# A change to a kernel

A Trainium2 kernel in raw Bass for eight cores. Each change is traced through the code before it is run; then its result is given, and at the end why.

## The inputs

From the reference program:

~~~python
D_MODEL = 1024
BATCH = 8
SEQ = 2048
DEPTH = 4
FOX_HEAD_DIM = 64
FOX_WIDTH = D_MODEL // 2
N_FOX_HEADS = FOX_WIDTH // FOX_HEAD_DIM
CONV_WIDTH = D_MODEL // 2
CONV_KERNEL = 3
N_MEM_HEADS = 4
MEM_HEAD_DIM = 128
MEM_WIDTH = N_MEM_HEADS * MEM_HEAD_DIM
MEM_TOKENS = 256
D_FF = -(-(8 * D_MODEL) // (3 * 256)) * 256
Q_BLOCK = 128
EPS = 1e-6
IN_SPLITS = (FOX_WIDTH, FOX_WIDTH, FOX_WIDTH, N_FOX_HEADS, CONV_WIDTH, CONV_WIDTH, CONV_WIDTH, D_MODEL, D_MODEL)
IN_WIDTH = sum(IN_SPLITS)
kernel_name = "fox_shortconv_gated_hybrid"
def setup_inputs(seed: int = 0) -> dict:
    key = jax.random.key(seed)
    ks = jax.random.split(key, 24)
    L, D = DEPTH, D_MODEL
    def w(k, shape, fan_in):
        return jax.random.normal(k, shape, jnp.float32) * (fan_in ** -0.5)
    def gain(k, shape):
        return 1.0 + 0.05 * jax.random.normal(k, shape, jnp.float32)
    return {
        "x": jax.random.normal(ks[0], (BATCH, SEQ, D), jnp.float32),
        "mem": jax.random.normal(ks[1], (BATCH, MEM_TOKENS, D), jnp.float32),
        "norm_mix": gain(ks[2], (L, D)),
        "w_in": w(ks[3], (L, D, IN_WIDTH), D),
        "b_f": 2.0 + 0.5 * jax.random.normal(ks[4], (L, N_FOX_HEADS), jnp.float32),
        "q_gain": gain(ks[5], (L, FOX_HEAD_DIM)),
        "k_gain": gain(ks[6], (L, FOX_HEAD_DIM)),
        "conv_w": w(ks[7], (L, CONV_KERNEL, CONV_WIDTH), CONV_KERNEL),
        "w_up_a": w(ks[8], (L, FOX_WIDTH, D), FOX_WIDTH),
        "w_up_b": w(ks[9], (L, CONV_WIDTH, D), CONV_WIDTH),
        "w_o": w(ks[10], (L, D, D), 2 * D),
        "norm_mem_q": gain(ks[11], (L, D)),
        "norm_mem_kv": gain(ks[12], (L, D)),
        "w_cq": w(ks[13], (L, D, MEM_WIDTH), D),
        "w_ckv": w(ks[14], (L, D, 2 * MEM_WIDTH), D),
        "cq_gain": gain(ks[15], (L, MEM_HEAD_DIM)),
        "ck_gain": gain(ks[16], (L, MEM_HEAD_DIM)),
        "w_co": w(ks[17], (L, MEM_WIDTH, D), MEM_WIDTH),
        "norm_ffn": gain(ks[18], (L, D)),
        "w_gu": w(ks[19], (L, D, 2 * D_FF), D),
        "w_down": w(ks[20], (L, D_FF, D), D_FF),
    }
~~~

## The kernel

This version passes the check below. Parts that the changes do not touch are left out, as marked.

~~~python
import numpy as np
import ml_dtypes
from contextlib import ExitStack
from dataclasses import dataclass
import concourse.bass as bass
import concourse.mybir as mybir
from concourse.bass_utils import run_bass_kernel_spmd
F32 = mybir.dt.float32
BF16 = mybir.dt.bfloat16
AF = mybir.ActivationFunctionType
ALU = mybir.AluOpType
D = 1024
T = 2048
DEPTH = 4
NB = 8
MEMT = 256
DFF = 2816
EPS = 1e-6
PV_GMIX, PV_GMQ, PV_GMKV, PV_GFFN = 0, 32, 64, 96
PV_QG, PV_KG, PV_CQG, PV_CKG = 128, 132, 136, 140
PV_CONV = 144
PV_BF = 192
PV_N = 196
PARTS = ((0, 11), (11, 11))
NW = 9
PANELS = {"qkv": (4, 3072, 3), "conv": (4, 3072, 3), "gate": (8, 3072, 3), "wo": (4, 2048, 2), "cq": (2, 2048, 2),
          "ck": (2, 2048, 2), "cv": (2, 2048, 2), "co": (2, 2048, 2), "gu": (22, 2048, 2), "down": (8, 2816, 3)}
def _host_consts():
    cb = np.zeros((128, 516), np.float32)
    cb[:64, :64] = 1.0 / 64
    cb[64:128, 64:128] = 1.0 / 64
    cb[:, 128:256] = 1.0 / 128
    cb[:, 256:384] = 1.0 / 1024
    cb[:, 384:512] = 1.0
    for g in range(4):
        for pr in range(4):
            for t in range(3):
                cb[32 * g + 3 * (2 * pr + g % 2) + t, 512 + pr] = -1.0
    return cb.astype(ml_dtypes.bfloat16)
# ... lines 40 to 57 left out
def _rows(w, kc):
    return w.reshape(DEPTH, kc, 128, w.shape[2]).transpose(0, 2, 1, 3)
# ... lines 60 to 63 left out
    def cols(w, starts, n):
        return np.concatenate([w[..., s:s + n] for s in starts], axis=-1).reshape(DEPTH, 128, -1)
# ... lines 66 to 81 left out
class Points:
    def __init__(self, nc, es):
        self.nc, self.es = nc, es
        self.sems, self.n, self.count_at = {}, {}, {}
    def mark(self, name, *key, by=1):
        if name not in self.sems:
            self.sems[name] = self.es.enter_context(self.nc.semaphore("s_" + name))
        self.n[name] = self.n.get(name, 0) + by
        self.count_at[(name,) + key] = self.n[name]
        return self.sems[name], by
    def restart(self):
        self.n = {}
class Inst:
    def then_inc(self, sem, by):
        return self
class Counting:
    def op(self, *args, **kw):
        return Inst()
# ... lines 100 to 102 left out
    def __init__(self, e, points):
        self.e, self.points, self.counting, self.come = e, points, isinstance(e, Counting), {}
    def wait_ge(self, name, *key):
        if self.counting:
            return
        v = self.points.count_at[(name,) + key]
        if self.come.get(name, 0) < v:
            self.e.wait_ge(self.points.sems[name], v)
            self.come[name] = v
    def free(self, place):
        for point in place[1]:
            self.wait_ge(*point)
        return place[0]
class Ring:
    def __init__(self, places, freed=None):
        self.places, self.i, self.freed = places, 0, {} if freed is None else freed
    def take(self, *free_at):
        p = self.places[self.i % len(self.places)]
        self.i += 1
        parts = p if isinstance(p, tuple) else (p,)
        before = []
        for q in parts:
            before += [point for point in self.freed.get(q, ()) if point not in before]
            self.freed[q] = free_at
        return parts[0], before
# ... lines 128 to 134 left out
    def __init__(self, add, order):
        self.add, self.order, self.next = add, order, 0
        self.busy, self.free_at = [False] * NW, [None] * NW
        self.cursor, self.at, self.used = 0, {}, []
# ... lines 139 to 154 left out
    def need(self, l, what, *a):
        key = (l, what) + a
        if key not in self.used:
            self.used.append(key)
        if not self.order:
            return 0
        assert key in self.at, ("no place for a panel before its use", key, self.busy, self.order[self.next])
        return self.at[key]
    def release(self, point, l, what, *a):
        if not self.order:
            return
        s = self.at.pop((l, what) + a)
        for q in range(s, s + PANELS[what][2]):
            self.busy[q], self.free_at[q] = False, point
        self.pump()
def plan(order=()):
    out = []
    bank_free = {}
    def add(kind, l, a, **res):
        out.append(Unit(kind, l, a, res))
    W = Weights(add, order)
    b8 = Ring(list(range(8)), bank_free)
# ... lines 177 to 180 left out
    xy = Ring([6, 7], bank_free)
    pj = [b8]
    obank, dbank = Ring([4], bank_free), Ring([5], bank_free)
    tiles = {}
    tmp, tr, tg, ty = Ring([0, 1, 2, 3], tiles), Ring([0, 1], tiles), Ring([2], tiles), Ring([3], tiles)
    sq, pt, psum, xb, raw = Ring([0, 1]), Ring([0, 1, 2, 3]), Ring([0, 1]), Ring([0, 1]), Ring([0, 1])
    def norm_a(l, w, tb):
        add("norm_a", l, (w, tb), p=[pt.take(("pe_nst", l, w, tb)) for _ in range(4)])
    def norm_b(l, w, tb, banks):
        add("norm_b", l, (w, tb), B=banks.take(("act_rl", l, w, tb)), t=tmp.take(("dve_u", l, w, tb, 7)))
    def f(l, tb):
        add("f", l, (tb,), B=pj[0].take(("act_fe", l, tb)), t=tmp.take(("dve_scan", l, tb)), c=tmp.take(("dve_ct", l, tb)),
            s=[psum.take((f"sp_ct{tb}", l)) for _ in range(2)])
    uses = {}
    def used_qkv(l, pr, point):
        uses[(l, pr)] = uses.get((l, pr), 0) + 1
        if uses[(l, pr)] == 12:
            W.release(point, l, "qkv", pr)
    def qk_a(l, pr, tb, which):
        add("qk_a", l, (pr, tb, which), w=W.need(l, "qkv", pr), B=pj[0].take(("dve_raw", l, pr, tb, which)),
            q=sq.take(("pe_qst", l, pr, tb, which)), x=raw.take(("dve_qk", l, pr, tb, which)))
        used_qkv(l, pr, ("pe_qk", l, pr, tb, which))
    def qk_b(l, pr, tb, which):
        add("qk_b", l, (pr, tb, which), B=pj[0].take(("act_qrsl", l, pr, tb, which)),
            t=tr.take(("dve_qk", l, pr, tb, which)))
    def v(l, pr, g):
        add("v", l, (pr, g), w=W.need(l, "qkv", pr), B=pj[0].take(("dve_v", l, pr, g)))
        used_qkv(l, pr, ("pe_v", l, pr, g))
    gs = {}
    def conv(l, c, tb, n):
        w = W.need(l, "conv", c)
        if n == 0:
            gs[0] = tg.take(("dve_cz", l, c, tb))
            add("conv", l, (c, tb, n), w=w, B=pj[0].take(("act_cc", l, c, tb)), g=gs[0])
        elif n == 1:
            gs[1], x = ty.take(("dve_cout", l, c, tb)), xb.take()[0]
            add("conv", l, (c, tb, n), w=w, B=pj[0].take(("dve_cz", l, c, tb)), g=gs[0], y=gs[1], x=(x, 1 - x))
        else:
            add("conv", l, (c, tb, n), w=w, B=pj[0].take(("dve_cout", l, c, tb)), y=gs[1])
            if tb == 3:
                W.release(("pe_conv", l, c, 3, 2), l, "conv", c)
    def score(l, pr, j, ii):
        add("score", l, (pr, j, ii), B=[spair.take(("act_exp", l, pr, j, ii, n)) for n in range(2)],
            p=[pt.take(("pe_sum" if ii >= 2 * j else "pe_pv", l, pr, j, ii), *([("dve_ps", l, pr, j, ii)] if j or ii else []))
               for _ in range(2)])
    def exp1(l, pr, j, ii):
        add("exp1", l, (pr, j, ii), s=psum.take(("pe_sum", l, pr, j, ii)) if j or ii else None)
    ob = {}
    def pv(l, pr, j, ii):
        if ii == 0:
            ob[0], ob[1] = obank.take(("dve_fin", l, pr, j)), dbank.take(("act_finl", l, pr, j))
        add("pv", l, (pr, j, ii), B=ob[0])
    def sums(l, pr, j, ii):
        add("sum", l, (pr, j, ii), B=ob[1])
    def fin(l, pr, j):
        add("fin", l, (pr, j), t=tr.take(("dve_fin", l, pr, j)))
    def proj(l, o, m, tb, w, banks):
        add("out", l, (o, m, tb), w=w, B=banks.take(("dve_res", l, o, m, tb)))
    def wo(l, tb):
        for m in range(8):
            proj(l, 0, m, tb, W.need(l, "wo", m // 2, tb // 2), b6)
            if tb % 2 == 1 and m % 2 == 1:
                W.release(("pe_out", l, 0, m, tb), l, "wo", m // 2, tb // 2)
    def co(l, tb, m0, m1):
        for m in range(m0, m1):
            proj(l, 1, m, tb, W.need(l, "co", m // 4, tb // 2), b6)
            if tb % 2 == 1 and m % 4 == 3:
                W.release(("pe_out", l, 1, m, tb), l, "co", m // 4, tb // 2)
    def down(l, part, tbs, again):
        for mp in range(4):
            w = W.need(l, "down", part * 4 + mp, again)
            for m in (2 * mp, 2 * mp + 1):
                for tb in tbs:
                    proj(l, 2 + part, m, tb, w, b8)
            W.release(("pe_out", l, 2 + part, m, tb), l, "down", part * 4 + mp, again)
            yield
    def ffn(l, c, tb, again, last):
        add("ffn", l, (c, tb), w=W.need(l, "gu", c, again), Bg=b8.take(("act_silu", l, c, tb)),
            Bu=b8.take(("dve_act", l, c, tb)), t=tmp.take(("dve_act", l, c, tb)))
        if last:
            W.release(("pe_ffn", l, c, tb), l, "gu", c, again)
# ... lines 262 to 279 left out
    def cqs(l, half):
        for n in range(half * 8, half * 8 + 9):
            if n < half * 8 + 8:
                h = n % 4
                add("mq1", l, (n,), w=W.need(l, "cq", h // 2, half), B=b6.take(("dve_mq", l, n)), q=sq.take(("pe_mqst", l, n)))
                if n % 8 == 5 or n % 8 == 7:
                    W.release(("pe_mq", l, n), l, "cq", h // 2, half)
            if n > half * 8:
                add("mq2", l, (n - 1,), B=b6.take(("act_mql", l, n - 1)), t=tmp.take(("dve_mq", l, n - 1)))
    def mq3(l, n):
        add("mq3", l, (n,), B=mpair.take(("act_mexp", l, n)), p=pt.take(("pe_mo", l, n)), s=psum.take(("pe_mo", l, n)))
    def mq4(l, n):
        add("mq4", l, (n,), Bo=b6.take(("dve_mo", l, n)), Bd=b6.take(("act_dnl", l, n)), t=tmp.take(("dve_mo", l, n)))
    def steps(l, half, others):
        for n in range(half * 8, half * 8 + 9):
            if n < half * 8 + 8:
                mq3(l, n)
            next(others, None)
            if n > half * 8:
                mq4(l, n - 1)
        for _ in others:
            pass
    def run(pieces, n=1):
        for _ in range(n):
            next(pieces, None)
    W.pump()
    for tb in range(4):
        add("xload", 0, (tb,))
    for l in range(DEPTH):
        add("first", l, ())
        def qkv(pr, tb):
            for w in (0, 1):
                qk_a(l, pr, tb, w)
            v(l, pr, tb)
            for w in (0, 1):
                qk_b(l, pr, tb, w)
        def convs(c, tb):
            for n in range(3):
                conv(l, c, tb, n)
        if l == 0:
            norm_a(l, 0, 0)
            norm_b(l, 0, 0, b8)
            f(l, 0)
            qkv(0, 0)
            norm_a(l, 0, 1)
            convs(0, 0)
            norm_b(l, 0, 1, b8)
            f(l, 1)
            qkv(0, 1)
            norm_a(l, 0, 2)
            convs(0, 1)
            norm_b(l, 0, 2, b8)
            norm_a(l, 0, 3)
        else:
            qkv(0, 0)
            f(l, 0)
            norm_b(l, 0, 2, b8)
            norm_a(l, 0, 3)
            qkv(0, 1)
            f(l, 1)
            convs(0, 0)
            convs(0, 1)
        norm_b(l, 0, 3, b8)
        qkv(0, 2)
        f(l, 2)
        qkv(0, 3)
        f(l, 3)
        pj[0] = xy
        rest = [(c, tb, n) for c in range(4) for tb in range(4) for n in range(3)][6:]
        def pieces(pr):
            for n in range(20):
                tb, d = n // 5, n % 5
                if pr == 3 or d > 2:
                    if rest:
                        conv(l, *rest.pop(0))
                    if pr < 3 and d == 3:
                        qk_b(l, pr + 1, tb, 1)
                elif d == 1:
                    v(l, pr + 1, tb)
                    qk_b(l, pr + 1, tb, 0)
                else:
                    qk_a(l, pr + 1, tb, d // 2)
                yield
        late, unsummed = [], []
        def values():
            pr, j, ii = late.pop(0)
            pv(l, pr, j, ii)
            unsummed.append((pr, j, ii))
            while len(unsummed) > (0 if ii >= 2 * j else 1):
                sums(l, *unsummed.pop(0))
            if ii == 2 * j + 1:
                fin(l, pr, j)
        for pr in range(4):
# ... lines 373 to 382 left out
        pj[0] = b8
        def gates_of(half):
            for m in range(8):
                w = W.need(l, "gate", m, half)
                for tb in (2 * half, 2 * half + 1):
                    add("gate", l, (m, tb), w=w, Bga=b6.take(("act_ga", l, m, tb)), Bua=b6.take(("dve_ma", l, m, tb)),
                        Bgb=b6.take(("act_gb", l, m, tb)), Bub=b6.take(("dve_mb", l, m, tb)),
                        ta=tmp.take(("dve_merge", l, m, tb)), tb=tmp.take(("dve_merge", l, m, tb)))
                    if tb % 2 == 1:
                        W.release(("pe_ub", l, m, tb), l, "gate", m, half)
                    yield
        kv = memkv(l)
        for n, _ in enumerate(gates_of(0)):
            if n >= 2:
                run(kv)
        for _ in kv:
# ... lines 399 to 409 left out
        def pairs(g):
            for n, _ in enumerate(g):
                if n % 3 != 1:
                    yield
# ... lines 414 to 425 left out
        def chunks(cs, tbs, again):
            for c in cs:
                for tb in tbs:
                    ffn6(l, c, tb, again, tb == tbs[-1])
                    yield
        def ffn6(l, c, tb, again, last):
            add("ffn", l, (c, tb), w=W.need(l, "gu", c, again), Bg=b6.take(("act_silu", l, c, tb)),
                Bu=b6.take(("dve_act", l, c, tb)), t=tmp.take(("dve_act", l, c, tb)))
            if last:
                W.release(("pe_ffn", l, c, tb), l, "gu", c, again)
# ... lines 436 to 439 left out
        def some(g, n):
            for _ in range(n):
                next(g)
                yield
# ... lines 444 to 451 left out
        for _ in e:
# ... lines 453 to 459 left out
        for _ in down(l, 0, (0, 1, 2, 3), 0):
# ... lines 461 to 464 left out
        for _ in down(l, 1, (0, 1), 0):
# ... lines 466 to 474 left out
        for _ in d:
# ... lines 476 to 481 left out
def build():
    nc = bass.Bass("TRN2", target_bir_lowering=False)
    x_d = nc.dram_tensor("x", [4, 128, 8, 512], F32, kind="ExternalInput").ap()
    mem_d = nc.dram_tensor("mem", [128, 8 * MEMT], F32, kind="ExternalInput").ap()
    cbf_d = nc.dram_tensor("cbf", [128, 516], BF16, kind="ExternalInput").ap()
    pv_d = nc.dram_tensor("pvec", [128, PV_N], F32, kind="ExternalInput").ap()
    wf_d = nc.dram_tensor("wf", [128, DEPTH * 64], F32, kind="ExternalInput").ap()
    W = {n: nc.dram_tensor(n, [DEPTH, k, 128, c], F32, kind="ExternalInput").ap() for n, (k, c, _) in PANELS.items()}
    out_d = nc.dram_tensor("out", [8, 4, 128, 512], F32, kind="ExternalOutput").ap()
    ct_d = nc.dram_tensor("ct", [DEPTH, 8, 3, T], BF16).ap()
    with ExitStack() as es:
        def sb(name, shape, dt):
            return es.enter_context(nc.sbuf_tensor(name, shape, dt))
        hT = sb("hT", [128, 8, T], F32)
        uT = sb("uT", [128, 8, T], BF16)
        KV = sb("KV", [128, 24576], BF16)
        WS = sb("WS", [128, NW * 1024], BF16)
        tmp = sb("tmp", [128, 4, 512], F32)
        PT = sb("PT", [128, 4, 2, 512], BF16)
        PS = sb("PS", [128, 2, 2, 512], BF16)
        sq = sb("sq", [128, 2, 512], BF16)
        L = sb("L", [128, 4, 8, 128], BF16)
        R = sb("R", [128, T], BF16)
        XB = sb("XB", [128, 2, 514], F32)
        raw = sb("raw", [128, 2, 512], F32)
# ... lines 507 to 512 left out
        ps = es.enter_context(nc.psum_tensor("ps", [128, 8, 512], F32))
        BD64, ONES128, ONESD, ONE1 = (cbf[:, 128 * i:128 * i + 128] for i in range(4))
        K = [KV[:, s * 2048:(s + 1) * 2048] for s in range(2)]
        V = [KV[:, 4096 + s * 2048:4096 + (s + 1) * 2048].rearrange("p (i c) -> p i c", c=128) for s in range(2)]
        MERGED = KV[:, 0:8192].rearrange("p (c t) -> p c t", c=8)
        QA = KV[:, 8192:16384].rearrange("p (c t) -> p c t", c=4)
        COUT = KV[:, 16384:24576].rearrange("p (c t) -> p c t", c=4)
        ACTT = KV[:, 0:22528].rearrange("p (c t) -> p c t", c=11)
        XBf = XB[:, :, :].rearrange("p a b -> p (a b)").bitcast(BF16)
        KMT = XBf[:, 0:1024].rearrange("p (h t) -> p h t", h=4)
        VM = XBf[:, 1024:2048].rearrange("p (i c) -> p i c", i=2)
        MRAW = PT[:, :, :, :].rearrange("p a b c -> p (a b c)").bitcast(F32).rearrange("p (k t) -> p k t", k=8)
        MEMNT = PS[:, :, :, :].rearrange("p a b c -> p (a b c)").rearrange("p (k t) -> p k t", k=8)
        ct3 = PS[:, :, :, :].rearrange("p a b c -> p (a b) c")
        def pcol(c):
            return pv[:, c:c + 1]
        def tbs(tb):
            return slice(tb * 512, (tb + 1) * 512)
        def panel(w, cols, off, kc, n):
            return WS[:, w * 1024:w * 1024 + cols].rearrange("p (k n) -> p k n", k=kc)[:, :, off:off + n]
        pts = Points(nc, es)
        mark = pts.mark
        units = plan()
        loads, qbank = {}, {}
        LAST = (3, 3, 7)
        def tensor_program(pe):
            def proj(b, wv, rhs, nk, u_of, *done):
                for k in range(nk):
                    if u_of is not None:
                        pe.wait_ge("dve_u", *u_of, k)
                    i = pe.e.matmul(ps[:, b, :], lhsT=wv[:, k, :], rhs=rhs(k), start=k == 0, stop=k == nk - 1)
                i.then_inc(*mark(*done))
            def loaded(w):
                pe.wait_ge(f"dma_w{w}", *loads[w])
            for u in units:
# ... lines 548 to 550 left out
                elif k == "norm_b":
                    w, tb = a
                    b = pe.free(r["B"])
                    for n in range(4):
                        pe.wait_ge("dve_nsum", l, w, tb, n // 2)
                        i = pe.e.matmul(ps[:, b, :], lhsT=ONESD, rhs=PT[:, normp[(l, w, tb)][n // 2 * 2], n % 2, :], start=n == 0,
                                        stop=n == 3)
                    i.then_inc(*mark("pe_nst", l, w, tb))
                elif k == "f":
                    tb, = a
                    b = pe.free(r["B"])
                    pe.wait_ge("dma_wf")
                    for c in range(8):
                        pe.wait_ge("dve_u", l, 0, tb, c)
                        i = pe.e.matmul(ps[0:8, b, :], lhsT=wf[:, l, c, :], rhs=uT[:, c, tbs(tb)], start=c == 0, stop=c == 7)
                    i.then_inc(*mark("pe_f", l, tb))
# ... lines 567 to 757 left out
        def scalar_program(act):
            def fn(out, in_, func, *done, **kw):
                act.e.activation(out=out, in_=in_, func=func, **kw).then_inc(*mark(*done))
            def rsqrt(t, b, n, *name):
                fn(t, ps[:, b, 0:n], AF.Ln, name[0] + "l", *name[1:], bias=pv2[:, 12:13], scale=1.0)
                act.wait_ge(name[0] + "l", *name[1:])
                fn(t, t, AF.Exp, name[0], *name[1:], scale=-0.5)
            act.wait_ge("dve_pv2")
            for u in units:
                k, l, a, r = u.kind, u.l, u.a, u.r
                if k == "norm_a":
                    w, tb = a
                    normp[(l,) + a] = [p[0] for p in r["p"]]
                    for q in range(4):
# ... lines 772 to 775 left out
                            act.wait_ge("dve_res", l - 1, 3, 2 * q + 1, tb)
                        else:
                            act.wait_ge("dve_res", l, w - 1, 2 * q + 1, tb)
                        fn(PT[:, p, :, :], hT[:, 2 * q:2 * q + 2, tbs(tb)], AF.Square, "act_nsq", l, w, tb, q)
                elif k == "norm_b":
                    w, tb = a
                    t = act.free(r["t"])
                    act.wait_ge("pe_nst", l, w, tb)
                    rsqrt(tmp[:, t, :], r["B"][0], 512, "act_r", l, w, tb)
                elif k == "f":
# ... lines 786 to 788 left out
                    fn(t, ps[0:8, r["B"][0], :], AF.Exp, "act_fe", l, tb, bias=pv2[0:8, 8 + l:9 + l], scale=-1.0)
                    act.wait_ge("act_fe", l, tb)
                    fn(t, t, AF.Ln, "act_fl", l, tb, bias=pv2[0:8, 13:14], scale=1.0)
                elif k == "qk_a":
# ... lines 793 to 885 left out
        def vector_program(dve):
# ... lines 887 to 896 left out
            for u in units:
                k, l, a, r = u.kind, u.l, u.a, u.r
                if k == "norm_a":
                    w, tb = a
                    p = [q[0] for q in r["p"]]
                    for n in range(2):
                        dve.wait_ge("act_nsq", l, w, tb, 2 * n + 1)
                        dve.e.tensor_tensor(out=PT[:, p[2 * n], :, :], in0=PT[:, p[2 * n], :, :], in1=PT[:, p[2 * n + 1], :, :],
                                            op=ALU.add).then_inc(*mark("dve_nsum", l, w, tb, n))
                elif k == "norm_b":
                    w, tb = a
                    base = (PV_GMIX, PV_GMQ, PV_GFFN)[w] + l * 8
                    if w == 0 and l:
# ... lines 910 to 912 left out
                    elif w == 2:
                        dve.wait_ge("pe_mq", l, tb * 4 + 3)
                    dve.wait_ge("act_r", l, w, tb)
                    for c in range(8):
                        dve.e.scalar_tensor_tensor(out=uT[:, c, tbs(tb)], in0=hT[:, c, tbs(tb)], scalar=pcol(base + c),
                                                   in1=tmp[:, r["t"][0], :], op0=ALU.mult, op1=ALU.mult
                                                   ).then_inc(*mark("dve_u", l, w, tb, c))
                elif k == "f":
                    tb, = a
                    t, c = tmp[0:8, r["t"][0], :], tmp[0:8, dve.free(r["c"]), :]
                    dve.wait_ge("act_fl", l, tb)
                    if tb:
                        dve.wait_ge("dve_carry", l, tb - 1)
                    dve.e.tensor_tensor_scan(out=c, data0=t, data1=t, initial=0.0 if tb == 0 else sm[0:8, tb - 1:tb],
                                             op0=ALU.add, op1=ALU.max).then_inc(*mark("dve_scan", l, tb))
                    dve.wait_ge("dve_scan", l, tb)
                    if tb < 3:
                        dve.e.tensor_copy(out=sm[0:8, tb:tb + 1], in_=c[:, 511:512]).then_inc(*mark("dve_carry", l, tb))
                        dve.wait_ge("dve_carry", l, tb)
                    for s in r["s"]:
                        dve.free(s)
                    for n in range(3):
                        dve.e.tensor_copy(out=ct3[0:8, n, :], in_=c).then_inc(
                            *(mark("dve_ct", l, tb) if n == 2 else mark("dve_ctn", l, tb, n)))
                        if n < 2:
                            dve.wait_ge("dve_ctn", l, tb, n)
                            dve.e.tensor_tensor(out=c, in0=c, in1=ct3[0:8, n, :], op=ALU.subtract).then_inc(*mark("dve_cf", l, tb, n))
                            dve.wait_ge("dve_cf", l, tb, n)
                elif k == "qk_a":
                    rtile[(l,) + a] = dve.free(r["x"])
                    dve.wait_ge("pe_qk", l, *a)
                    dve.e.tensor_copy(out=raw[:, r["x"][0], :], in_=ps[:, r["B"][0], :]).then_inc(*mark("dve_raw", l, *a))
                elif k == "qk_b":
                    pr, tb, which = a
                    if l:
                        dve.wait_ge("pe_out", l - 1, 3, 7, 3)
                    if which == 1 and pr > 1:
                        dve.wait_ge("pe_s", l, pr - 2, 3, 7, 1)
                    dst = QA[:, pr, tbs(tb)] if which == 0 else K[pr % 2][:, tbs(tb)]
                    dve.wait_ge("act_qrs", l, *a)
# ... lines 953 to 956 left out
                elif k == "v":
                    pr, g = a
                    if l:
                        dve.wait_ge("pe_out", l - 1, 3, 7, 3)
                    if pr > 1:
                        dve.wait_ge("pe_pv", l, pr - 2, 3, 7)
                    dve.wait_ge("pe_v", l, pr, g)
                    dve.e.tensor_copy(out=V[pr % 2][:, 4 * g:4 * g + 4, :],
                                      in_=ps[:, r["B"][0], :].rearrange("p (a b) -> p a b", b=128)).then_inc(*mark("dve_v", l, pr, g))
                elif k == "exp1" and r["s"] is not None:
# ... lines 967 to 969 left out
                    c0 = 128 * (2 * ii + 1 - 4 * j) if diag else 0
                    dve.wait_ge("pool_mask" if diag else "act_exp", l, *a, 1)
                    dve.e.tensor_tensor(out=PS[:, s, :, c0:512], in0=PT[:, p[0], :, c0:512], in1=PT[:, p[1], :, c0:512],
                                        op=ALU.add).then_inc(*mark("dve_ps", l, *a))
# ... lines 974 to 978 left out
                elif k == "conv":
                    c, tb, n = a
                    w0, w1, w2 = (pcol(PV_CONV + (l * 3 + i) * 4 + c) for i in range(3))
                    if n == 1:
                        x, before = r["x"]
                        if l:
                            dve.wait_ge("pe_mo", l - 1, 15)
                            dve.wait_ge("pe_out", l - 1, 3, 7, 3)
                        if tb == 0:
                            dve.e.memset(ap=XB[:, x, 0:2], constant=0.0).then_inc(*mark("dve_xb0", l, c, tb))
                        else:
                            dve.wait_ge("dve_cz", l, c, tb - 1)
                            dve.e.tensor_copy(out=XB[:, x, 0:2], in_=XB[:, before, 512:514]).then_inc(*mark("dve_xb0", l, c, tb))
                        dve.wait_ge("act_cc", l, c, tb)
                        dve.wait_ge("pe_conv", l, *a)
                        dve.e.tensor_tensor(out=XB[:, x, 2:514], in0=ps[:, r["B"][0], :], in1=tmp[:, r["g"][0], :],
                                            op=ALU.mult).then_inc(*mark("dve_cz", l, c, tb))
                        y = tmp[:, dve.free(r["y"]), :]
                        dve.wait_ge("dve_xb0", l, c, tb)
                        dve.wait_ge("dve_cz", l, c, tb)
                        dve.e.tensor_scalar(out=y, in0=XB[:, x, 0:512], scalar1=w0, scalar2=None,
                                            op0=ALU.mult).then_inc(*mark("dve_y", l, c, tb, 0))
                        dve.wait_ge("dve_y", l, c, tb, 0)
                        dve.e.scalar_tensor_tensor(out=y, in0=XB[:, x, 1:513], scalar=w1, in1=y, op0=ALU.mult,
                                                   op1=ALU.add).then_inc(*mark("dve_y", l, c, tb, 1))
                        dve.wait_ge("dve_y", l, c, tb, 1)
                        dve.e.scalar_tensor_tensor(out=y, in0=XB[:, x, 2:514], scalar=w2, in1=y, op0=ALU.mult,
                                                   op1=ALU.add).then_inc(*mark("dve_y", l, c, tb, 2))
                    elif n == 2:
                        dve.wait_ge("dve_y", l, c, tb, 2)
                        dve.wait_ge("pe_conv", l, *a)
                        dve.e.tensor_tensor(out=COUT[:, c, tbs(tb)], in0=ps[:, r["B"][0], :], in1=tmp[:, r["y"][0], :],
                                            op=ALU.mult).then_inc(*mark("dve_cout", l, c, tb))
                elif k == "gate":
                    m, tb = a
# ... lines 1014 to 1022 left out
                    else:
                        dve.wait_ge("pe_out", l, 0, 7, 1)
                    dve.wait_ge("dve_ma", l, m, tb)
                    dve.wait_ge("dve_mb", l, m, tb)
# ... lines 1027 to 1033 left out
                    dve.e.tensor_tensor(out=hT[:, m, tbs(tb)], in0=ps[:, r["B"][0], :], in1=hT[:, m, tbs(tb)],
                                        op=ALU.add).then_inc(*mark("dve_res", l, o, m, tb))
# ... lines 1036 to 1082 left out
        def gpsimd_program(pool):
            pool.e.dma_start(out=wf[:, :, :, :].rearrange("p l k n -> p (l k n)"), in_=wf_d[:, :]).then_inc(*mark("dma_wf", by=16))
            pool.wait_ge("sp_x02")
            for u in units:
                k, l, a, r = u.kind, u.l, u.a, u.r
                if k == "load":
                    w, before = r["w"]
                    for point in before:
                        pool.wait_ge(*point)
                    cols = PANELS[a[0]][1]
                    pool.e.dma_start(out=WS[:, w * 1024:w * 1024 + cols], in_=W[a[0]][l, a[1]], max_dma_last_dim=2048
                                     ).then_inc(*mark(f"dma_w{w}", l, *a, by=16))
                elif k == "qk_a":
                    x = raw[:, r["x"][0], :]
                    q = pool.free(r["q"])
                    pool.wait_ge("dve_raw", l, *a)
                    pool.e.tensor_tensor(out=sq[:, q, :], in0=x, in1=x, op=ALU.mult).then_inc(*mark("pool_qsq", l, *a))
                elif k == "exp1":
                    pr, j, ii = a
                    if ii >= 2 * j:
                        for n in range(2):
                            c0 = 128 * (2 * ii + n - 4 * j)
                            pm = PT[:, ptile[(l,) + a][n], :, c0:c0 + 128]
                            pool.wait_ge("act_exp", l, *a, n)
                            pool.e.affine_select(out=pm, in_=pm, pattern=[[0, 2], [1, 128]], compare_op=ALU.is_ge, fill=0.0,
                                                 base=0, channel_multiplier=-1).then_inc(*mark("pool_mask", l, *a, n))
        def sync_program(sp):
            for dst, src in ((cbf, cbf_d), (pv, pv_d)):
                sp.e.dma_start(out=dst[:, :], in_=src[:, :]).then_inc(*mark("sp_const", by=16))
            for u in units:
                k, l, a, r = u.kind, u.l, u.a, u.r
                if k == "xload":
                    tb, = a
                    if tb in (1, 2):
                        sp.wait_ge(f"dma_w{(0, 3)[tb - 1]}", 0, ("qkv", "conv")[tb - 1], 0)
                    for q in range(4):
                        sp.e.dma_start(out=hT[:, 2 * q:2 * q + 2, tbs(tb)], in_=x_d[tb, :, 2 * q:2 * q + 2, :]
                                       ).then_inc(*mark(f"sp_x{tb}{q}", by=16))
                elif k == "f":
                    tb, = a
                    sp.wait_ge("dve_ct", l, tb)
                    sp.e.dma_start(out=ct_d[l, :, :, tbs(tb)], in_=ct3[0:8, 0:3, :]).then_inc(*mark(f"sp_ct{tb}", l, by=16))
                    sp.wait_ge(f"sp_ct{tb}", l)
                    if l:
                        sp.wait_ge("pe_s", l - 1, *LAST, 1)
                    sp.wait_ge("dve_L")
                    sp.wait_ge("dve_R")
                    for g in range(4):
                        rows = ct_d[l].rearrange("h t n -> (h t) n")
                        sp.e.dma_start(out=R[32 * g:32 * g + 24, tbs(tb)], in_=rows[:, tbs(tb)]).then_inc(*mark(f"sp_lr{tb}", l, by=16))
                        for pr in range(4):
                            keys = ct_d[l, 2 * pr + g % 2, :, tbs(tb)].rearrange("t (i two s) -> t i two s", two=2, s=128)
                            sp.e.dma_start(out=L[32 * g + 24:32 * g + 27, pr, 2 * tb:2 * tb + 2, :], in_=keys[:, :, g // 2, :]
                                           ).then_inc(*mark(f"sp_lr{tb}", l, by=16))
                elif k == "memr" or (k == "memn" and l):
                    sp.wait_ge("pe_sum", l, *LAST)
                    sp.e.dma_start(out=PT[:, :, :, :].rearrange("p a b c -> p (a b c)").bitcast(F32), in_=mem_d[:, :]
                                   ).then_inc(*mark("sp_mem", l, by=16))
# ... lines 1141 to 1145 left out
        qsq, ptile, pstile, mtile, normp, sbank, rtile = {}, {}, {}, {}, {}, {}, {}
# ... lines 1147 to 1150 left out
        block = es.enter_context(nc.Block())
# ... lines 1152 to 1157 left out
def make_in_maps(inputs):
    ws = _host_panels({n: np.asarray(v, dtype=np.float32) for n, v in inputs.items()})
    cbf, pvec = _host_consts(), _host_pvec(inputs)
    x, mem = np.asarray(inputs["x"], np.float32), np.asarray(inputs["mem"], np.float32)
    maps = []
    for b in range(x.shape[0]):
        m = {"x": np.ascontiguousarray(x[b].reshape(4, 512, 8, 128).transpose(0, 3, 2, 1)),
             "mem": np.ascontiguousarray(mem[b].reshape(MEMT, 8, 128).transpose(2, 1, 0)).reshape(128, 8 * MEMT),
             "cbf": cbf, "pvec": pvec}
        m.update(ws)
        maps.append(m)
    return maps
def kernel(**inputs):
    inputs = {k: np.asarray(v) for k, v in inputs.items()}
    nc = build()
    maps = make_in_maps(inputs)
    res = run_bass_kernel_spmd(nc, maps, core_ids=list(range(NB)))
    out = np.stack([np.asarray(r["out"], dtype=np.float32).transpose(1, 3, 0, 2).reshape(T, D) for r in res.results], axis=0)
    return out
~~~

## The check

Each version is built for the chip and then run in the instruction-level simulator with its race detector on. The run must end, and the outputs must be finite and agree with the reference within bounds. A version can fail by a data race, a semaphore race, a deadlock, NaN or inf, wrong values, a read of memory that it has not written, or a refusal by the build. The simulator fills memory that was never written with NaN and refuses most reads of bytes that still belong to an earlier tile. The race detector takes semaphore waits and drains, with what follows from them, as order. Queue order serves between TensorE's matmuls and transposes, except in the row-tile case below; on another engine it does not order a compute instruction's write after an earlier compute instruction's read, whatever the distance. It also counts as data races, when nothing orders them, two engines on one PSUM bank and 32-partition quadrant, reads included; two matmuls from different row tiles of one tiling mode into one bank and quadrant; and two Pool instructions in which different Q7 cores both read or both write the same 16 partitions, the cores being counted from each operand's start partition. A wait on an engine's compute instruction covers its earlier compute instructions. Most reads of SBUF or PSUM bytes last written under another tensor's name are refused, padding included.

## Change 1, to the kernel above

~~~diff
--- before.py
+++ after.py
@@ -183,14 +183,22 @@
     obank, dbank = Ring([4], bank_free), Ring([5], bank_free)
     tiles = {}
     tmp, tr, tg, ty = Ring([0, 1, 2, 3], tiles), Ring([0, 1], tiles), Ring([2], tiles), Ring([3], tiles)
-    sq, pt, psum, xb, raw = Ring([0, 1]), Ring([0, 1, 2, 3]), Ring([0, 1]), Ring([0, 1]), Ring([0, 1])
+    npt = Ring([4, 5, 6, 7])
+    sq, pt, psum, raw = Ring([0, 1]), Ring([0, 1, 2, 3]), Ring([0, 1]), Ring([0, 1])
+    nt = {}
     def norm_a(l, w, tb):
-        add("norm_a", l, (w, tb), p=[pt.take(("pe_nst", l, w, tb)) for _ in range(4)])
-    def norm_b(l, w, tb, banks):
-        add("norm_b", l, (w, tb), B=banks.take(("act_rl", l, w, tb)), t=tmp.take(("dve_u", l, w, tb, 7)))
+        tiles_of = npt if w == 0 and tb > 1 else pt
+        add("norm_a", l, (w, tb), p=[tiles_of.take(("pe_nst", l, w, tb)) for _ in range(4)])
+    def norm_b(l, w, tb, banks, parts=1):
+        nt[(w, tb)] = tmp.take(("dve_u", l, w, tb, 7))
+        add("norm_b", l, (w, tb), B=banks.take(("act_rl", l, w, tb)), t=nt[(w, tb)])
+        if parts == 1:
+            norm_u(l, w, tb, 0, 1)
+    def norm_u(l, w, tb, part, parts):
+        n = 8 // parts
+        add("norm_u", l, (w, tb), t=nt[(w, tb)], c=range(part * n, part * n + n))
     def f(l, tb):
-        add("f", l, (tb,), B=pj[0].take(("act_fe", l, tb)), t=tmp.take(("dve_scan", l, tb)), c=tmp.take(("dve_ct", l, tb)),
-            s=[psum.take((f"sp_ct{tb}", l)) for _ in range(2)])
+        add("f", l, (tb,), B=pj[0].take(("act_fe", l, tb)), t=tmp.take(("dve_scan", l, tb)), c=tmp.take(("pool_ct", l, tb)))
     uses = {}
     def used_qkv(l, pr, point):
         uses[(l, pr)] = uses.get((l, pr), 0) + 1
@@ -213,8 +221,8 @@
             gs[0] = tg.take(("dve_cz", l, c, tb))
             add("conv", l, (c, tb, n), w=w, B=pj[0].take(("act_cc", l, c, tb)), g=gs[0])
         elif n == 1:
-            gs[1], x = ty.take(("dve_cout", l, c, tb)), xb.take()[0]
-            add("conv", l, (c, tb, n), w=w, B=pj[0].take(("dve_cz", l, c, tb)), g=gs[0], y=gs[1], x=(x, 1 - x))
+            gs[1] = ty.take(("dve_cout", l, c, tb))
+            add("conv", l, (c, tb, n), w=w, B=pj[0].take(("dve_cz", l, c, tb)), g=gs[0], y=gs[1])
         else:
             add("conv", l, (c, tb, n), w=w, B=pj[0].take(("dve_cout", l, c, tb)), y=gs[1])
             if tb == 3:
@@ -307,10 +315,11 @@
         add("xload", 0, (tb,))
     for l in range(DEPTH):
         add("first", l, ())
-        def qkv(pr, tb):
+        def qkv_a(pr, tb):
             for w in (0, 1):
                 qk_a(l, pr, tb, w)
             v(l, pr, tb)
+        def qkv_b(pr, tb):
             for w in (0, 1):
                 qk_b(l, pr, tb, w)
         def convs(c, tb):
@@ -319,46 +328,76 @@
         if l == 0:
             norm_a(l, 0, 0)
             norm_b(l, 0, 0, b8)
+            qkv_a(0, 0)
             f(l, 0)
-            qkv(0, 0)
             norm_a(l, 0, 1)
+            qkv_b(0, 0)
             convs(0, 0)
             norm_b(l, 0, 1, b8)
+            convs(1, 0)
+            qkv_a(0, 1)
             f(l, 1)
-            qkv(0, 1)
             norm_a(l, 0, 2)
+            qkv_b(0, 1)
             convs(0, 1)
             norm_b(l, 0, 2, b8)
+            convs(1, 1)
             norm_a(l, 0, 3)
+            rest = [(0, 2), (0, 3), (1, 2), (1, 3)] + [(c, tb) for c in (2, 3) for tb in range(4)]
         else:
-            qkv(0, 0)
+            qkv_a(0, 0)
             f(l, 0)
-            norm_b(l, 0, 2, b8)
+            norm_b(l, 0, 2, b8, 2)
+            qkv_b(0, 0)
+            norm_u(l, 0, 2, 0, 2)
+            qkv_a(0, 1)
             norm_a(l, 0, 3)
-            qkv(0, 1)
             f(l, 1)
+            norm_u(l, 0, 2, 1, 2)
+            qkv_b(0, 1)
             convs(0, 0)
-            convs(0, 1)
-        norm_b(l, 0, 3, b8)
-        qkv(0, 2)
-        f(l, 2)
-        qkv(0, 3)
-        f(l, 3)
+            rest = [(c, tb) for c in range(4) for tb in range(4)][1:]
+        rest = [x + (n,) for x in rest for n in range(3)]
         pj[0] = xy
-        rest = [(c, tb, n) for c in range(4) for tb in range(4) for n in range(3)][6:]
+        owed = []
+        def piece(kind, *a):
+            if kind == "conv":
+                conv(l, *a)
+            elif kind == "f":
+                f(l, *a)
+            elif kind == "v":
+                v(l, *a)
+            else:
+                qk_a(l, *a)
+            for b in owed:
+                qk_b(l, *b)
+            owed[:] = [a] if kind == "qk" else []
+        def block(pr, tb):
+            return [("qk", pr, tb, 0), ("v", pr, tb), ("qk", pr, tb, 1)]
+        def some_conv(n):
+            taken, rest[:] = rest[:n], rest[n:]
+            return [("conv",) + x for x in taken]
+        def spread(xs, ys):
+            n, m = len(xs), len(ys)
+            return [x for _, x in sorted([((i + .5) / n, x) for i, x in enumerate(xs)] + [((i + .4) / m, y) for i, y in enumerate(ys)])]
         def pieces(pr):
+            if pr == 0:
+                ps = block(0, 2) + [("f", 2)] + some_conv(3) + block(0, 3) + [("f", 3)] + some_conv(3)
+                for tb in range(4):
+                    ps += block(1, tb)
+            elif pr < 3:
+                ps = spread([x for tb in range(4) for x in block(pr + 1, tb)], some_conv(len(rest) // (5 - pr) if l else 6))
+            else:
+                ps = some_conv(len(rest))
+            done = 0
             for n in range(20):
-                tb, d = n // 5, n % 5
-                if pr == 3 or d > 2:
-                    if rest:
-                        conv(l, *rest.pop(0))
-                    if pr < 3 and d == 3:
-                        qk_b(l, pr + 1, tb, 1)
-                elif d == 1:
-                    v(l, pr + 1, tb)
-                    qk_b(l, pr + 1, tb, 0)
-                else:
-                    qk_a(l, pr + 1, tb, d // 2)
+                if pr == 0 and n == 1:
+                    norm_b(l, 0, 3, xy, 4)
+                if pr == 0 and 1 <= n < 5:
+                    norm_u(l, 0, 3, n - 1, 4)
+                while done < len(ps) and done * 20 < (n + 1) * len(ps):
+                    piece(*ps[done])
+                    done += 1
                 yield
         late, unsummed = [], []
         def values():
@@ -523,7 +562,8 @@
         VM = XBf[:, 1024:2048].rearrange("p (i c) -> p i c", i=2)
         MRAW = PT[:, :, :, :].rearrange("p a b c -> p (a b c)").bitcast(F32).rearrange("p (k t) -> p k t", k=8)
         MEMNT = PS[:, :, :, :].rearrange("p a b c -> p (a b c)").rearrange("p (k t) -> p k t", k=8)
-        ct3 = PS[:, :, :, :].rearrange("p a b c -> p (a b) c")
+        ct3 = COUT[:, 3, 512:2048].rearrange("p (n t) -> p n t", n=3)
+        NT = [PT[:, i, :, :] for i in range(4)] + [KV[:, c:c + 1024].rearrange("p (a b) -> p a b", a=2) for c in (2048, 3072, 6144, 7168)]
         def pcol(c):
             return pv[:, c:c + 1]
         def tbs(tb):
@@ -553,7 +593,7 @@
                     b = pe.free(r["B"])
                     for n in range(4):
                         pe.wait_ge("dve_nsum", l, w, tb, n // 2)
-                        i = pe.e.matmul(ps[:, b, :], lhsT=ONESD, rhs=PT[:, normp[(l, w, tb)][n // 2 * 2], n % 2, :], start=n == 0,
+                        i = pe.e.matmul(ps[:, b, :], lhsT=ONESD, rhs=NT[normp[(l, w, tb)][n // 2 * 2]][:, n % 2, :], start=n == 0,
                                         stop=n == 3)
                     i.then_inc(*mark("pe_nst", l, w, tb))
                 elif k == "f":
@@ -776,7 +816,9 @@
                             act.wait_ge("dve_res", l - 1, 3, 2 * q + 1, tb)
                         else:
                             act.wait_ge("dve_res", l, w - 1, 2 * q + 1, tb)
-                        fn(PT[:, p, :, :], hT[:, 2 * q:2 * q + 2, tbs(tb)], AF.Square, "act_nsq", l, w, tb, q)
+                        if l and p > 3:
+                            act.wait_ge("pe_out", l - 1, 3, 7, 3)
+                        fn(NT[p], hT[:, 2 * q:2 * q + 2, tbs(tb)], AF.Square, "act_nsq", l, w, tb, q)
                 elif k == "norm_b":
                     w, tb = a
                     t = act.free(r["t"])
@@ -901,9 +943,9 @@
                     p = [q[0] for q in r["p"]]
                     for n in range(2):
                         dve.wait_ge("act_nsq", l, w, tb, 2 * n + 1)
-                        dve.e.tensor_tensor(out=PT[:, p[2 * n], :, :], in0=PT[:, p[2 * n], :, :], in1=PT[:, p[2 * n + 1], :, :],
+                        dve.e.tensor_tensor(out=NT[p[2 * n]], in0=NT[p[2 * n]], in1=NT[p[2 * n + 1]],
                                             op=ALU.add).then_inc(*mark("dve_nsum", l, w, tb, n))
-                elif k == "norm_b":
+                elif k == "norm_u":
                     w, tb = a
                     base = (PV_GMIX, PV_GMQ, PV_GFFN)[w] + l * 8
                     if w == 0 and l:
@@ -913,7 +955,7 @@
                     elif w == 2:
                         dve.wait_ge("pe_mq", l, tb * 4 + 3)
                     dve.wait_ge("act_r", l, w, tb)
-                    for c in range(8):
+                    for c in r["c"]:
                         dve.e.scalar_tensor_tensor(out=uT[:, c, tbs(tb)], in0=hT[:, c, tbs(tb)], scalar=pcol(base + c),
                                                    in1=tmp[:, r["t"][0], :], op0=ALU.mult, op1=ALU.mult
                                                    ).then_inc(*mark("dve_u", l, w, tb, c))
@@ -928,16 +970,6 @@
                     dve.wait_ge("dve_scan", l, tb)
                     if tb < 3:
                         dve.e.tensor_copy(out=sm[0:8, tb:tb + 1], in_=c[:, 511:512]).then_inc(*mark("dve_carry", l, tb))
-                        dve.wait_ge("dve_carry", l, tb)
-                    for s in r["s"]:
-                        dve.free(s)
-                    for n in range(3):
-                        dve.e.tensor_copy(out=ct3[0:8, n, :], in_=c).then_inc(
-                            *(mark("dve_ct", l, tb) if n == 2 else mark("dve_ctn", l, tb, n)))
-                        if n < 2:
-                            dve.wait_ge("dve_ctn", l, tb, n)
-                            dve.e.tensor_tensor(out=c, in0=c, in1=ct3[0:8, n, :], op=ALU.subtract).then_inc(*mark("dve_cf", l, tb, n))
-                            dve.wait_ge("dve_cf", l, tb, n)
                 elif k == "qk_a":
                     rtile[(l,) + a] = dve.free(r["x"])
                     dve.wait_ge("pe_qk", l, *a)
@@ -946,6 +978,8 @@
                     pr, tb, which = a
                     if l:
                         dve.wait_ge("pe_out", l - 1, 3, 7, 3)
+                    if pr == 1:
+                        dve.wait_ge("pe_nst", l, 0, 3)
                     if which == 1 and pr > 1:
                         dve.wait_ge("pe_s", l, pr - 2, 3, 7, 1)
                     dst = QA[:, pr, tbs(tb)] if which == 0 else K[pr % 2][:, tbs(tb)]
@@ -958,6 +992,8 @@
                     pr, g = a
                     if l:
                         dve.wait_ge("pe_out", l - 1, 3, 7, 3)
+                    if pr == 1:
+                        dve.wait_ge("pe_nst", l, 0, 3)
                     if pr > 1:
                         dve.wait_ge("pe_pv", l, pr - 2, 3, 7)
                     dve.wait_ge("pe_v", l, pr, g)
@@ -980,15 +1016,16 @@
                     c, tb, n = a
                     w0, w1, w2 = (pcol(PV_CONV + (l * 3 + i) * 4 + c) for i in range(3))
                     if n == 1:
-                        x, before = r["x"]
+                        x = c % 2
                         if l:
                             dve.wait_ge("pe_mo", l - 1, 15)
                             dve.wait_ge("pe_out", l - 1, 3, 7, 3)
                         if tb == 0:
                             dve.e.memset(ap=XB[:, x, 0:2], constant=0.0).then_inc(*mark("dve_xb0", l, c, tb))
                         else:
-                            dve.wait_ge("dve_cz", l, c, tb - 1)
-                            dve.e.tensor_copy(out=XB[:, x, 0:2], in_=XB[:, before, 512:514]).then_inc(*mark("dve_xb0", l, c, tb))
+                            dve.wait_ge("dve_y", l, c, tb - 1, 2)
+                            dve.e.tensor_copy(out=XB[:, x, 0:2], in_=XB[:, x, 512:514]).then_inc(*mark("dve_xb0", l, c, tb))
+                        dve.wait_ge("dve_xb0", l, c, tb)
                         dve.wait_ge("act_cc", l, c, tb)
                         dve.wait_ge("pe_conv", l, *a)
                         dve.e.tensor_tensor(out=XB[:, x, 2:514], in0=ps[:, r["B"][0], :], in1=tmp[:, r["g"][0], :],
@@ -1007,6 +1044,8 @@
                     elif n == 2:
                         dve.wait_ge("dve_y", l, c, tb, 2)
                         dve.wait_ge("pe_conv", l, *a)
+                        if c == 3:
+                            dve.wait_ge("sp_ct3", l)
                         dve.e.tensor_tensor(out=COUT[:, c, tbs(tb)], in0=ps[:, r["B"][0], :], in1=tmp[:, r["y"][0], :],
                                             op=ALU.mult).then_inc(*mark("dve_cout", l, c, tb))
                 elif k == "gate":
@@ -1092,6 +1131,23 @@
                     cols = PANELS[a[0]][1]
                     pool.e.dma_start(out=WS[:, w * 1024:w * 1024 + cols], in_=W[a[0]][l, a[1]], max_dma_last_dim=2048
                                      ).then_inc(*mark(f"dma_w{w}", l, *a, by=16))
+                elif k == "f":
+                    tb, = a
+                    c = tmp[0:8, r["c"][0], :]
+                    pool.wait_ge("dve_scan", l, tb)
+                    if tb < 3:
+                        pool.wait_ge("dve_carry", l, tb)
+                    if tb:
+                        pool.wait_ge(f"sp_ct{tb - 1}", l)
+                    elif l:
+                        pool.wait_ge("pe_out", l - 1, 3, 7, 3)
+                    for n in range(3):
+                        pool.e.tensor_copy(out=ct3[0:8, n, :], in_=c).then_inc(
+                            *(mark("pool_ct", l, tb) if n == 2 else mark("pool_ctn", l, tb, n)))
+                        if n < 2:
+                            pool.wait_ge("pool_ctn", l, tb, n)
+                            pool.e.tensor_tensor(out=c, in0=c, in1=ct3[0:8, n, :], op=ALU.subtract).then_inc(*mark("pool_cf", l, tb, n))
+                            pool.wait_ge("pool_cf", l, tb, n)
                 elif k == "qk_a":
                     x = raw[:, r["x"][0], :]
                     q = pool.free(r["q"])
@@ -1114,14 +1170,14 @@
                 if k == "xload":
                     tb, = a
                     if tb in (1, 2):
-                        sp.wait_ge(f"dma_w{(0, 3)[tb - 1]}", 0, ("qkv", "conv")[tb - 1], 0)
+                        sp.wait_ge(f"dma_w{(0, 6)[tb - 1]}", 0, ("qkv", "conv")[tb - 1], tb - 1)
                     for q in range(4):
                         sp.e.dma_start(out=hT[:, 2 * q:2 * q + 2, tbs(tb)], in_=x_d[tb, :, 2 * q:2 * q + 2, :]
                                        ).then_inc(*mark(f"sp_x{tb}{q}", by=16))
                 elif k == "f":
                     tb, = a
-                    sp.wait_ge("dve_ct", l, tb)
-                    sp.e.dma_start(out=ct_d[l, :, :, tbs(tb)], in_=ct3[0:8, 0:3, :]).then_inc(*mark(f"sp_ct{tb}", l, by=16))
+                    sp.wait_ge("pool_ct", l, tb)
+                    sp.e.dma_start(out=ct_d[l, :, :, tbs(tb)], in_=ct3[0:8, :, :]).then_inc(*mark(f"sp_ct{tb}", l, by=16))
                     sp.wait_ge(f"sp_ct{tb}", l)
                     if l:
                         sp.wait_ge("pe_s", l - 1, *LAST, 1)
~~~

### Trace

**Step 1. Hunks in order.**
- Rings: `xb` goes; `npt = Ring([4, 5, 6, 7])` is added for `norm_a` tiles with `w == 0 and tb > 1`.
- `norm_b` is split: the tile is taken there, while the uT writes move to `norm_u` units of 8/parts chunks. The tile's free point stays `("dve_u", l, w, tb, 7)`.
- `f` drops its `psum` tiles; its c tile is now freed at `pool_ct`.
- `conv` drops x, and the XB half becomes `c % 2`.
- The front of each layer is reordered, with `norm_u` in halves for l > 0.
- `pieces` is rebuilt: `norm_b(l, 0, 3, xy, 4)` and four `norm_u` quarters sit among the pieces of pr 0.
- `ct3` moves from PS to COUT[:, 3, 512:2048]; `NT` adds KV columns 2048, 3072, 6144 and 7168.
- PE, Activation and Vector norm code use NT, with extra waits on `pe_out` and `pe_nst`.
- The three-way split of c moves from Vector to Pool; SP waits `pool_ct`.
- XB: a wait on `dve_y` of the previous tb, and an earlier wait on `dve_xb0`.
- SP's wait for xload 2 moves to `dma_w6`, panel conv 1.

**Step 2. New NT tiles.** Columns 2048 to 4095 are K[1] and 6144 to 8191 are V[1]. Could a norm tile meet live K or V? K[1] and V[1] of this layer are first written by qk_b and v with pr == 1, both behind `dve.wait_ge("pe_nst", l, 0, 3)`. The previous layer's ACTT readers end at pe_out(l-1, 3, 7, 3), which the Activation writer awaits when `l and p > 3`. PE reads NT under `dve_nsum`, as before. The lines that choose p in `norm_a` are left out in part. What is printed closes the question.

**Step 3. ct3 in COUT.** COUT starts at KV column 16384, so ct3 covers 16384 + 6144 + 512 = 23040 to 24575. ACTT ends at 22528, so they are disjoint. Does anything overwrite ct3 before the DMA reads it? Conv c == 3 awaits `sp_ct3`, and Pool at tb > 0 awaits `sp_ct{tb-1}`. Pool's chain carries the earlier DMAs into sp_ct3. For tb == 0 with l > 0, Pool awaits pe_out(l-1, 3, 7, 3), which follows the gate matmuls on COUT in the PE stream. This closes.

**Step 4. Pool arithmetic.** `pool.e.tensor_copy(out=ct3[0:8, n, :], in_=c)` and the subtract work on SBUF only, as the Trainium skill's GPSIMD page requires. All operands start at partition 0, so one core serves them. Each dependent pair is separated by `pool_ctn` or `pool_cf`. The subtract overwrites c after Vector's carry read, which is ordered by `pool.wait_ge("dve_carry", l, tb)`; at tb 3 there is no such read. The next holder of c's tile awaits pool_ct. No defect appears.

**Step 5. XB.** With x = c % 2, tb > 0 reads columns 512:514 and writes 0:2 of the same half, after `dve.wait_ge("dve_y", l, c, tb - 1, 2)`, which covers all three reads. For tb == 0 of c + 2, the earlier conv n == 2 already awaited dve_y of (c, 3, 2). The write of 2:514 follows the wait on `dve_xb0`, so the copied columns are read first. It is ordered.

**Step 6. tmp tiles across the split norm.** The tile is now held from `norm_b` until the last `norm_u`. Is any unit between them made to wait for dve_u 7? The rings `tmp`, `tr`, `tg`, `ty` share the dictionary `tiles`. For layer 0, tmp's takes by hand:
- norm_b(0): tile 0.
- f(0): t = 1, c = 2.
- norm_b(1): tile 3.
- f(1): t = 0, c = 1.
- norm_b(2): tile 2.
- norm_b(3), in pieces(0) at n == 1: the eighth take, provided f(2) has not come first.

**Step 7. pieces(0) by hand.** The list has 3 + 1 + 3 + 3 + 1 + 3 + 12 = 26 entries: 0 qk(0,2,0), 1 v, 2 qk(0,2,1), 3 f(2), 4, 5 and 6 conv (0,2) with n 0, 1, 2, 7 qk(0,3,0) and so on. The loop runs while done * 20 < (n + 1) * 26.
- n = 0: limit 26, entries 0 and 1.
- n = 1: `norm_b` and norm_u part 0 (chunks 0, 1) come first; limit 52, entry 2.
- n = 2: norm_u part 1; limit 78, entry 3, which is f(2).
- n = 3: norm_u part 2 (chunks 4, 5); limit 104, entries 4 (80) and 5 (100).
- n = 4: norm_u part 3 (chunks 6, 7); limit 130, entry 6.

So f(2) follows norm_b(3), which therefore takes tile 3 and sets `tiles[3]` to dve_u(0, 0, 3, 7). f(2) takes 0 and 1. The qk_b units use `tr`, tiles 0 and 1. None of these changes `tiles[3]`.

**Step 8. Entry 5.** Conv n == 1 runs `gs[1] = ty.take(("dve_cout", l, c, tb))`, and `ty = Ring([3], tiles)`. Its "before" list is therefore dve_u(0, 0, 3, 7). The Vector program then executes `y = tmp[:, dve.free(r["y"]), :]`, and `free` calls `wait_ge` on that point.

Has Vector issued that increment by then? dve_u counts 8 for each of tb 0, 1 and 2, then 2 + 2 + 2 for parts 0 to 2: 30. The awaited count is 32. Chunks 6 and 7 belong to norm_u part 3, which is emitted at n = 4, after entry 5 in the unit list.

Only Vector marks dve_u, and its one stream follows that list. It waits for 32 while the two missing increments stand behind the wait.

**Step 9. Can the wait be skipped?** `come` suppresses only values already awaited on this engine. No Vector instruction printed awaits dve_u at 32 earlier, and an earlier wait at 32 would stall the same way. The order inside the generator does not depend on lines 373 to 382, which only advance it. The omitted `pump` only inserts load units and takes no tmp tile. The stall holds on every schedule.

Before the change, `norm_b` issued all eight chunks in one unit, so ty never met an unfinished norm in Vector's own stream.

**Step 10. Remaining places.** The uses of uT block 3 start at entry 7, after all quarters. Panels qkv 0, conv 0 and conv 1 fill slots 0 to 8, which agrees with `dma_w6` for conv 1; `pump` is left out. In later layers the first split norm has the same shape of hazard with tr tiles 0 and 1, depending on where tmp stands; layer 0 stops before that matters.

**Step 11. Weighing.** Steps 2 to 5 show ordered accesses in the new buffers. The certain fault is in layer 0: Vector, at conv (0, 2, 1), waits for its own later dve_u increments 31 and 32. No printed race or refusal is met before it. The forecast is that the run stalls and is reported as a deadlock.

Verdict before the run: it deadlocks (chance of passing: 4 in 100).

### Result

The version deadlocked.

~~~text
DeadlockException: Deadlock detected!
simulate(): machine quiescent with 5 timeline(s) still parked — deadlock:
  Core 0: DVE waits for an instruction of its own.
  Core 0: DVE is stuck at I-8860 (EventSemaphore, just before kernel.py:1036): s_dve_u (Sem171) is 30 and must be >= 32. DVE I-8870 (TensorScalarPtr, kernel.py:959) would add 1, but comes 10 instructions after this wait, on the same engine; 353 more instructions would add to it.
  Core 0: ACT is stuck at I-655 (EventSemaphore, just before kernel.py:800): s_dve_ps (Sem181) is 2 and must be >= 3. DVE I-8869 (TensorTensor, kernel.py:1008) would add 1, but comes 9 instructions after I-8860, where DVE is stuck; 301 more instructions would add to it.
  Core 0: PL is stuck at I-6993 (EventSemaphore, just before kernel.py:1155): s_dve_raw (Sem172) is 6 and must be >= 7. DVE I-8880 (TensorCopy, kernel.py:976) would add 1, but comes 20 instructions after I-8860, where DVE is stuck; 121 more instructions would add to it.
  Core 0: PE is stuck at I-16584 (EventSemaphore, just before kernel.py:583): s_dve_u (Sem171) is 30 and must be >= 31. DVE I-8870 (TensorScalarPtr, kernel.py:959) would add 1, but comes 10 instructions after I-8860, where DVE is stuck; 353 more instructions would add to it.
  Core 0: SP is stuck at I-137 (EventSemaphore, just before kernel.py:1180): s_pool_ct (Sem161) is 3 and must be >= 4. PL I-7014 (TensorCopy, kernel.py:1145) would add 1, but comes 21 instructions after I-6993, where PL is stuck; 12 more instructions would add to it.
~~~

## Trying a fix

Step 8 found it: s_dve_u is 30, the wait needs 32, and norm_u part 3 follows conv (0, 2, 1). The repair finishes each split norm before a conv or f needs its tile. Tile 3 avoids tr's 0 and 1, mending the hazard step 10 suspects.

~~~diff
--- before.py
+++ after.py
@@ -191,5 +191,5 @@
         add("norm_a", l, (w, tb), p=[tiles_of.take(("pe_nst", l, w, tb)) for _ in range(4)])
     def norm_b(l, w, tb, banks, parts=1):
-        nt[(w, tb)] = tmp.take(("dve_u", l, w, tb, 7))
+        nt[(w, tb)] = (tmp if parts == 1 else ty).take(("dve_u", l, w, tb, 7))
         add("norm_b", l, (w, tb), B=banks.take(("act_rl", l, w, tb)), t=nt[(w, tb)])
         if parts == 1:
@@ -353,6 +353,6 @@
             qkv_a(0, 1)
             norm_a(l, 0, 3)
+            norm_u(l, 0, 2, 1, 2)
             f(l, 1)
-            norm_u(l, 0, 2, 1, 2)
             qkv_b(0, 1)
             convs(0, 0)
@@ -393,7 +393,7 @@
             for n in range(20):
                 if pr == 0 and n == 1:
-                    norm_b(l, 0, 3, xy, 4)
-                if pr == 0 and 1 <= n < 5:
-                    norm_u(l, 0, 3, n - 1, 4)
+                    norm_b(l, 0, 3, xy, 2)
+                if pr == 0 and 1 <= n < 3:
+                    norm_u(l, 0, 3, n - 1, 2)
                 while done < len(ps) and done * 20 < (n + 1) * len(ps):
                     piece(*ps[done])
~~~

Both halves of norm 3 now precede f(2) and entry 5, and norm 2 ends before f(1). Between halves only qk_b or fin may take tr tiles 0 and 1, while the norm holds 3, whatever the tmp cursor. No memory is added. The cursor shifts for later units, but each of those holds its tiles within one unit or, for an unsplit norm, within `norm_b` and the `norm_u` right behind it. The risk left is a second fault behind the early stall, in later layers or omitted lines. Chance of passing: 77 in 100.

The patched version passed the check.

The run confirms that the stall is gone and shows no second fault; the patched version was not run on a chip. The patch cures the fault: dve_u 7 is now issued before any conv or `f` that could wait for it. It gives up the four quarters of norm 3 for two halves, and the place of `f(l, 1)` ahead of norm 2's last half. The forecast's "only qk_b or fin" rests on left-out lines. No hunk was tested alone.

## Why change 1 failed

The rule is in the code: `free` turns a tile's free point into a wait on the taking engine, and one queue issues in order, so a wait for increments that stand behind it on that queue is never met. A chip would hang too; the Trainium skill's page on debugging hangs lists unsatisfiable semaphore waits as a cause.

Before the change, one `norm_b` unit issued all eight chunks, so no later taker of the tile could stand between them.

The trace in hindsight. Steps 7 and 8 decided it, and their numbers hold. Step 2 rested partly on left-out lines of `norm_a`, step 3 on left-out gate matmuls reading COUT, and step 10 on the unprinted `pump`. The result confirms step 8's claim that Vector waits at 30 of 32 for its own later increments; the patched version's run shows no fault in the NT, ct3, Pool or XB changes, which it keeps.

Step 10's second hazard, a later layer's held tile meeting `tr` tiles 0 and 1, is absent from the patched version, which takes tile 3 through `ty`; whether the failing version would meet it was not run.

To carry over. When a unit that holds a ring tile is split into parts interleaved with other units, replay every ring that shares the tile's free-point dictionary, and check that no unit between the parts makes the engine that must issue the last part wait, directly or through another engine, for that same part.
